# A change to a kernel

A Trainium2 kernel in raw Bass. Each change is traced through the code before it is run; then its result is given, and at the end why.

## The inputs

From the reference program:

~~~python
D_MODEL = 2048
BATCH = 1
SEQ = 256
DEPTH = 1
N_META = 16
BLOCK = 128
PAD = BLOCK - N_META
MIX_W = D_MODEL
GROUP_W = MIX_W // 4
SSM_W = GROUP_W
SSM_H = 16
SSM_G = SSM_W // SSM_H
SSM_P = 64
ML_HEADS = 4
ML_DH = GROUP_W // ML_HEADS
ML_CONV = 4
FX_HEADS = 4
FX_DH = GROUP_W // FX_HEADS
POOL_WINDOWS = (2, 4, 8, 16)
POOL_GW = GROUP_W // len(POOL_WINDOWS)
D_FF = 4 * D_MODEL
EPS = 1e-6
NEG = -1e30
IN_SPLIT = (SSM_W, GROUP_W, GROUP_W, GROUP_W, GROUP_W, ML_HEADS, ML_HEADS, GROUP_W, GROUP_W, GROUP_W, FX_HEADS, GROUP_W)
IN_COLS = sum(IN_SPLIT)
F32 = jnp.float32
_first_inputs = first_inputs
_narrow_inputs = first_inputs
DEPTH_2 = 2
MLA_HEADS = 8
MLA_NOPE_DIM = 128
MLA_ROPE_DIM = 64
MLA_V_DIM = 128
Q_LORA_RANK = 512
KV_LORA_RANK = 256
MLA_WIDTH = MLA_HEADS * MLA_V_DIM
RET_HEADS = 8
RET_QK_DIM = 128
RET_V_DIM = 128
RET_WIDTH = RET_HEADS * RET_V_DIM
RET_CHUNK = 128
MIX_WIDTH = MLA_WIDTH + RET_WIDTH
D_FF_2 = 4 * D_MODEL
Q_BLOCK = 128
def setup_inputs(seed=0):
    out = dict(first_inputs(seed))
    for name, value in second_inputs(seed + 1).items():
        if name != "x":
            out[name + "_2"] = value
    return out
def setup_inputs(seed=0):
    import zlib
    import numpy as np
    out = dict(_drawn_inputs(seed))
    spreads = {}
    factors = {'attn_norm_2': 8.0,
     'q_norm_2': 8.0,
     'kv_norm_2': 8.0,
     'w_uq_2': 4.157,
     'beta_attn_2': 64.0,
     'beta_ret_2': 8.0,
     'mlp_norm_2': 8.0,
     'final_norm_2': 7.726}
    for name, (base, spread) in spreads.items():
        noise = np.random.default_rng([zlib.crc32(name.encode()), seed]).standard_normal(out[name].shape)
        drawn = base * np.exp(spread * noise) if base else spread * noise
        out[name] = __import__('jax').numpy.asarray(drawn.astype(out[name].dtype))
    for name, factor in factors.items():
        out[name] = (out[name] * factor).astype(out[name].dtype)
    return out
~~~

## The kernel

This version passes the check below. Parts that the changes do not touch are left out, as marked.

~~~python
import math
from contextlib import ExitStack
import numpy as np
import concourse.bass as bass
from concourse import mybir
F32 = mybir.dt.float32
F32R = mybir.dt.float32r
I32 = mybir.dt.int32
ALU = mybir.AluOpType
ACT = mybir.ActivationFunctionType
AX = mybir.AxisListType
P = 128
D = 2048
KD = D // P
CHUNKS = D // 512
SEQ = 256
RT = SEQ // P
META = 16
L = META + SEQ
FF = 4 * D
EPS = 1e-6
# ... lines 22 to 28 left out
DH = 128
TAPS = 4
SSM_G, SSM_H, SSM_P = 32, 16, 64
ST = SSM_G * SSM_P // P
# ... lines 33 to 37 left out
W_IN2 = 4928
C_Q, C_KV, C_KR, C_RQ, C_RK, C_RV, C_RG = 0, 512, 768, 832, 1856, 2880, 3904
HEADS2 = 8
DN, DR = 128, 64
# ... lines 42 to 45 left out
V_PRE_MIX, V_PRE_FFN, V_LAM_RE, V_LAM_IM, V_LOG_DT, V_D, V_GLU_B, V_CONV, V_ML_G, V_POOL = (
    0, 16, 32, 48, 64, 80, 84, 92, 124, 128)
V_LAYER, V_PER_LAYER = 132, 54
V_ATTN, V_QN, V_KVN, V_BETA, V_MLP = 0, 16, 20, 22, 38
# ... lines 50 to 53 left out
def constants():
# ... lines 55 to 63 left out
    parts = dict(
        ident=np.eye(P),
        eps=np.full((P, 1), EPS),
# ... lines 67 to 73 left out
    at, place = 0, {}
# ... lines 75 to 78 left out
NORM = dict(ss=1, rsr=1, tr=8, trhi=8, xt=8)
STAGES = dict(
    first_norm=dict(ss=1, rsr=1, xn=2, tr=KD, trhi=KD, xt=KD), w_in1=dict(quad=10, tile=18, evA=36),
    w_out=dict(quad=5, half=1), post=dict(sq=RT, ssum=RT, ss=RT, mo0=CHUNKS, resid0=CHUNKS, resid=CHUNKS),
    pre_ffn=NORM, up=dict(quad=16, tile=48, uph=64, upd=64), down=dict(quad=16, sth=64, stl=64, half=1),
    col=dict(col=1), pre_attn=NORM, w_in2a=dict(quad=4, evA=4, evD=4, half=1),
# ... lines 85 to 92 stand in the diff
             5: (COL_MQ, T_MQ), 6: (COL_MQ + 512, T_MK), 7: (COL_PU, T_PU), 8: (COL_MQ + 1024, T_MV),
             9: (COL_MQ + 1536, T_MO)}
LAST = 9
def tiles_before(q):
    return 0 if q == 0 else 4 * (q - 1)
MIX_PANELS = [("mix", 0), ("glu", 0), ("glu", 1), ("mix", 1), ("glu", 2), ("glu", 3)] + [("mix", i) for i in range(2, 16)]
MIX_ORDER = (4, 5, 6, 7, 0, 1, 2, 3)
def mix_bank(r, n):
    return 4 * (n // 2) + 2 * r + n % 2
# ... lines 102 to 107 stand in the diff
class Steps:
    def __init__(self):
        self.n = {k: 0 for stage in STAGES.values() for k in stage}
        self.per_layer = {k: sum(STAGES[s].get(k, 0) for s in LAYER) for k in self.n}
        self.layer = None
    def stage(self, name):
        at = {}
        for k, steps in STAGES[name].items():
            n = self.n[k]
            at[k] = n if self.layer is None else self.layer * self.per_layer[k] + n
            self.n[k] = n + steps
        return at
    def peek(self, name):
        n = dict(self.n)
        at = self.stage(name)
        self.n = n
        return at
# ... lines 125 to 131 left out
def build(nc, A, out, place, n_const):
    with ExitStack() as ctx:
# ... lines 134 to 136 left out
        whi = sb("whi", [P, 2, 2048], F32R)
        wlo = sb("wlo", [P, 2, 2048], F32R)
        xT_at = -(-nc.sbuf_base // 32) * 32
        xT1 = sb("xT", [P, KD, 2, L], F32R)
        xT = xT1[:, :, :, :].rearrange("p k s t -> p (k s t)")[:, 0:KD * 2 * SEQ].rearrange(
            "p (k n) -> p k n", k=KD)
        under = nc.alloc_sbuf_tensor_at("under_xT", [P, KD * 2 * L], F32, offset=xT_at)
        stage_at = -(-nc.sbuf_base // 32) * 32
        stage = sb("stage", [P, 4, 2 * SEQ], F32R)
# ... lines 146 to 148 left out
        small = sb("small", [P, 2048])
        cst = sb("cst", [P, n_const])
        cols = sb("cols", [P, V_ALL])
        lcol = sb("lcol", [P, V_PER_LAYER])
        ss = sb("ss", [P, 24])
        ss_parts = ss[:, 16:24]
        rs = sb("rs", [P, 16])
        R_ATTN, R_Q, R_KV, R_MLA, R_FFN, R_POST = 0, 2, 4, 6, 8, 10
        ps = ctx.enter_context(nc.psum_tensor("ps", [P, 8, 512], F32))
        def const(name, rows=P):
            at, n = place[name]
            return cst[0:rows, at:at + n]
        ident = const("ident")
        eps = const("eps")
        select = const("select", HEADS1).rearrange("p (h n) -> p h n", h=HEADS1)
        def carve(mem, at, *shape):
            n = int(np.prod(shape))
            v = mem[:, at:at + n]
            if len(shape) == 2:
                return v.rearrange("p (a b) -> p a b", a=shape[0])
            if len(shape) == 3:
                return v.rearrange("p (a b c) -> p a b c", a=shape[0], b=shape[1])
            return v
        hT = carve(big, 0, FF // P, SEQ)
        pT = carve(big, 0, 36, L)
        WORK = 36 * L
# ... lines 175 to 179 left out
        zb = carve(big, WORK + 1024, 2, ST, 32)
# ... lines 181 to 203 left out
        FINE, COARSE = 16, L // 16
# ... lines 205 to 214 left out
        proj = carve(big, 0, RT, W_IN2)
        qn = carve(big, RT * W_IN2, RT, HEADS2, DN + DR)
        HW = RT * W_IN2 + RT * 1536
        qkT = carve(big, HW, 2, 512)
        soft = carve(big, HW + 1024, 2, 384)
        prob = carve(big, HW + 1792, 2, 384)
        probT = carve(big, HW + 2560, 2, 384)
        kv = carve(under, 4608, RT, HEADS2, 256)
        qrT = carve(small, 0, 2, SEQ)
        krT = carve(small, 512, SEQ)
# ... lines 225 to 230 stand in the diff
        pos_f = sb("pos_f", [P, RT])
        tq1, tq2 = carve(small, 1408, 8, 32), carve(small, 1664, 8, 32)
        up_lo = sb("up_lo", [P, 2, SEQ])
# ... lines 234 to 236 left out
        names = ["raw0", "raw1", "raw2", "raw3", "rawg0", "rawg1", "rawg2", "rawg3",
                 "ar", "bct", "bt", "bu", "bur", "col", "cols", "cpy", "ct", "cv1", "cv2", "dS", "em", "evA",
                 "evD", "evT", "fe", "fin", "fl", "fmix", "fn", "fp", "fsc", "ft", "fv", "fx", "g1", "g2",
                 "g3", "g4", "g5", "gel", "gn", "gsh", "gst", "hi", "hn", "ld_cst", "ld_dt", "dtr", "ld_gain", "ld_gb",
# ... lines 241 to 248 stand in the diff
            return ps[0:rows, bank, at:at + n]
        @block.sync
        def _(sp):
            st = Steps()
            def quad(Q, src, view, first=False):
                for u in range(4):
                    if not first:
                        sp.wait_ge(sig["lo"], 4 * Q + u - 3)
                    sp.dma_start(view(raw[:, u, :]), src(u)).then_inc(sig[f"raw{u}"], 16)
            def plain(width):
                return lambda slot: slot[:, 0:width]
            def tiled(k, width):
                return lambda slot: slot[:, 0:k * width].rearrange("p (k n) -> p k n", k=k)
# ... lines 262 to 265 left out
            def square(w, rows0, c0):
                return w[rows0:rows0 + 512, c0].rearrange("(k p) n -> p k n", p=P)
# ... lines 268 to 337 left out
            with sp.Fori(0, DEPTH2) as layer:
# ... lines 339 to 349 left out
                quad(st.stage("w_uq")["quad"], lambda u: w[u * P:u * P + P, :], plain(1536))
                w = of("w_ukv_2")
                quad(st.stage("w_ukv")["quad"], lambda u: w[(u % 2) * P:(u % 2) * P + P,
# ... lines 353 to 361 stand in the diff
                    st.stage(name)
                st.leave()
            for i in range(2 * RT):
                r, c = i // 2, slice(i % 2 * (D // 2), i % 2 * (D // 2) + D // 2)
                sp.wait_ge(sig["fin"], i + 1)
                sp.dma_start(out[0, r * P:(r + 1) * P, c], mo[:, r, c]).then_inc(sig["st_out"], 16)
            sp.wait_ge(sig["st_out"], 16 * 2 * RT)
        @block.tensor
        def _(pe):
            st = Steps()
            mm, tr = pe.matmul, pe.transpose
            def panel_rows(s, chunks, x_of, start, stop, at=0, bank_of=lambda r, n: 4 * r + n, free=None, half=False):
                for r in range(RT):
                    for part, w in ((0, whi), (0, wlo), (1, whi)):
                        for n, (c0, width) in enumerate(chunks):
                            bank = bank_of(r, n)
# ... lines 378 to 384 left out
            def xT_of(k):
                return lambda part, r: xT[:, k, part * SEQ + r * P:part * SEQ + (r + 1) * P]
            def need_panel(Q, u):
                pe.wait_ge(sig["lo"], 4 * Q + u + 1)
            def rows(name, ready=None, free=None, first=0, x_of=xT_of):
                at = st.stage(name)
                chunks = [(n * 512, 512) for n in range(4)]
                for k in range(KD):
                    need_panel(at["quad"], k)
                    if ready:
                        ready(k)
                    panel_rows(k % 2, chunks, x_of((first + k) % KD), k == 0, k == KD - 1, free=free if k == 0 else None,
                               half="half" in at and k == KD - 1).then_inc(sig["pan"], 1)
            def tile_banks(at, tile, ready):
                for b in range(KD // 2):
                    ready(b)
                    for j in range(2):
                        for r in range(RT):
                            last = tr(psum(b, P, at=SEQ * j + P * r), tile(2 * b + j, r), ident)
                    last.then_inc(sig["tr"], 1)
            def norm(name, resid):
                at = st.stage(name)
                tile_banks(at, lambda k, r: x[:, r, k * P:(k + 1) * P],
                           lambda b: pe.wait_ge(sig["resid"], resid["resid"] + b // 2 + 1))
                return at
            def tiles_left(at):
                return lambda r, n: pe.wait_ge(sig["xt"], at["xt"] + 4 * r + n + 1)
# ... lines 412 to 727 left out
            with pe.Fori(0, DEPTH2) as layer:
# ... lines 729 to 764 left out
                for k in range(4):
                    need_panel(at["quad"], k)
                    panel_rows(k % 2, [(0, 512), (512, 512), (1024, 512)],
                               lambda part, r: stage[:, k, part * SEQ + r * P:part * SEQ + (r + 1) * P],
                               k == 0, k == 3, bank_of=lambda r, n: Q_BANKS[r][n],
                               free=left_by_c if k == 0 else None, half=k == 3).then_inc(sig["pan"], 1)
                evq, at = at, st.stage("w_ukv")
                pe.wait_ge(sig["xt"], lora["xt"] + 3)
                def left_by_q(half):
                    def wait(r, n):
                        bank = 4 * r + 2 * half + n
# ... lines 776 to 778 left out
                for u in range(4):
                    half, k = divmod(u, 2)
                    need_panel(at["quad"], u)
                    panel_rows(u % 2, [(0, 512), (512, 512)], xT_of(k), k == 0, k == 1,
# ... lines 783 to 789 stand in the diff
                        pe.wait_ge(sig["evA"], evk["evA"] + 2)
                    if i == 8:
                        pe.wait_ge(sig["rope"], rope["rope"] + 2)
                    if i >= 2:
                        pe.wait_ge(sig["evT"], at["evT"] + (i if i >= 8 else i - 1))
# ... lines 795 to 810 left out
                def head_scores(i):
# ... lines 812 to 814 left out
                    if i >= 2:
                        pe.wait_ge(sig["dS"], at["dS"] + i - 1)
                    t = qkT[:, i % 2, :]
                    bank = 2 + i % 2
                    if i < 8:
                        mm(psum(bank, SEQ), t[:, SEQ:SEQ + P], t[:, 0:SEQ], start=True, stop=True)
                        last = mm(psum(bank, P, at=SEQ), t[:, SEQ + P:2 * SEQ], t[:, P:SEQ], start=True, stop=True)
                    else:
# ... lines 823 to 841 stand in the diff
                        v = [proj[:, r, C_RV + h * P:C_RV + (h + 1) * P] for r in range(RT)]
                    else:
# ... lines 844 to 856 stand in the diff
                    if 1 <= step < 17:
                        head_scores(step - 1)
                    if 2 <= step < 10:
                        head_values(step - 2)
                    if 11 <= step < 19:
# ... lines 862 to 877 stand in the diff
        @block.scalar
        def _(act):
            st = Steps()
            fn = act.activation
            def split(Q, u, width, used=True):
                act.wait_ge(sig[f"raw{u}"], 16 * (Q + 1))
                if used:
                    act.wait_ge(sig["pan"], 4 * Q + u - 1)
                act.copy(whi[:, u % 2, 0:width], raw[:, u, 0:width]).then_inc(sig["hi"], 1)
            def quad(Q, width, then={}, begun=0):
                for u in range(4):
                    if u >= begun:
                        split(Q, u, width)
                    if u + 1 in then:
                        then[u + 1]()
# ... lines 893 to 902 left out
            def norm_hi(at, gains, first=0, banks=range(KD // 2)):
                for b in banks:
                    act.wait_ge(sig["tr"], at["tr"] + b + 1)
                    for j in range(2):
                        k = (first + 2 * b + j) % KD
                        last = fn(xT[:, k, 0:SEQ], psum(b, SEQ, at=SEQ * j), ACT.Copy, scale=gains[:, k:k + 1])
                    last.then_inc(sig["trhi"], 1)
            def norm(name, gains, at_big, col):
                at = st.stage(name)
                def square(r):
                    fn(big[:, at_big + r * D:at_big + (r + 1) * D], x[:, r, :], ACT.Square,
                       accum_out=ss[:, col + r:col + r + 1])
                def scales():
                    square(1)
                    act.drain()
                    fn(rs[:, col:col + RT], ss[:, col:col + RT], ACT.Sqrt, scale=1.0 / D, bias=eps).then_inc(sig["ss"], 1)
                return at, square, {1: lambda: norm_hi(at, gains, banks=FIRST_BANKS),
                            2: lambda: (norm_hi(at, gains, banks=LAST_BANKS), square(0)), 3: scales}
# ... lines 921 to 924 left out
                Q, t0, u0 = at["quad"], at["tile"], at["upd"]
# ... lines 926 to 940 left out
            def down(last_tiles):
                at = st.stage("down")
                def four(i, between=None):
                    for u in range(4):
                        split(at["quad"] + i, u, D)
                        act.copy(stage[:, u, 0:SEQ], hT[:, bass.ds(i * 4 + u, 1), :].rearrange("p o n -> p (o n)"))\
                            .then_inc(sig["sth"], 1)
                        if u == 0 and between:
                            between()
                four(0, last_tiles)
                with act.Fori(1, STAGES["down"]["quad"]) as i:
                    four(i)
                return at
# ... lines 954 to 1181 left out
            with act.Fori(0, DEPTH2) as layer:
# ... lines 1183 to 1267 left out
                def decays(i):
                    if i >= 2:
                        act.wait_ge(sig["dS"], at["dS"] + i - 1)
                    fn(decay[:, i % 2, :], const("rel"), ACT.Exp, scale=LOG_GAMMA[i]).then_inc(sig["wr"], 1)
                def softmax(i):
                    m = i - 8
                    act.wait_ge(sig["nb"], at["nb"] + m + 1)
                    if m >= 2:
                        act.wait_ge(sig["xp"], at["xp"] + m - 1)
                    for r, (c0, c1) in enumerate(((0, P), (P, 384))):
# ... lines 1278 to 1324 stand in the diff
            fn(big[:, 4096:6144], x[:, 0, :], ACT.Square, accum_out=ss[:, 0:1])
            act.wait_ge(sig["resid"], st.n["resid"])
            fn(big[:, 6144:8192], x[:, 1, :], ACT.Square, accum_out=ss[:, 1:2])
            act.drain()
            fn(rs[:, 0:RT], ss[:, 0:RT], ACT.Sqrt, scale=1.0 / D, bias=eps).then_inc(sig["ss"], 1)
        @block.vector
        def _(dve):
            st = Steps()
            tt, ts, stt, copy = dve.tensor_tensor, dve.tensor_scalar, dve.scalar_tensor_tensor, dve.tensor_copy
            MUL, ADD, SUB = ALU.mult, ALU.add, ALU.subtract
            def split(Q, u, width):
                dve.wait_ge(sig["hi"], 4 * Q + u + 1)
                tt(wlo[:, u % 2, 0:width], raw[:, u, 0:width], whi[:, u % 2, 0:width].bitcast(F32), SUB).then_inc(sig["lo"], 1)
            def quad(Q, width, then={}, begun=0):
                for u in range(4):
                    if u >= begun:
                        split(Q, u, width)
                    if u + 1 in then:
                        then[u + 1]()
# ... lines 1344 to 1353 left out
            def norm_lo(at, gains, first=0, banks=range(KD // 2)):
                for b in banks:
                    dve.wait_ge(sig["trhi"], at["trhi"] + b + 1)
                    for j in range(2):
                        k = (first + 2 * b + j) % KD
                        last = stt(xT[:, k, SEQ:2 * SEQ], psum(b, SEQ, at=SEQ * j), gains[:, k:k + 1],
                                   xT[:, k, 0:SEQ].bitcast(F32), MUL, SUB)
                    last.then_inc(sig["xt"], 1)
# ... lines 1362 to 1414 left out
            def add_to_x(name, at, pan, scale=None):
                st.stage(name)
                for r in range(RT):
                    complete(r, at, pan)
                    for n in range(CHUNKS):
                        c = slice(n * 512, (n + 1) * 512)
                        if scale:
                            last = stt(x[:, r, c], psum(4 * r + n), scale(r), x[:, r, c], MUL, ADD)
                        else:
                            last = tt(x[:, r, c], x[:, r, c], psum(4 * r + n), ADD)
                        if r:
                            last.then_inc(sig["resid"], 1)
# ... lines 1427 to 1801 left out
            with dve.Fori(0, DEPTH2) as layer:
# ... lines 1803 to 1846 left out
                def q_rows():
                    dve.wait_ge(sig["pan"], 4 * q["quad"] + 4)
                    flat = qn[:, 1, :, :].rearrange("p h n -> p (h n)")
                    for bank in Q_LEAVE[1]:
                        n = Q_BANKS[1].index(bank)
                        ts(flat[:, n * 512:(n + 1) * 512], psum(bank), rs[:, R_Q + 1:R_Q + 2], None, MUL).then_inc(sig["evD"], 1)
                k = st.stage("w_ukv")
                quad(k["quad"], 1024, {1: q_rows})
                for half in range(2):
                    dve.wait_ge(sig["pan"], 4 * k["quad"] + 2 * half + 2)
                    for n in range(2):
                        ts(kv[:, 1, 4 * half + 2 * n:4 * half + 2 * n + 2, :].rearrange("p h n -> p (h n)"),
# ... lines 1859 to 1865 stand in the diff
                    bank = 2 + i % 2
                    s_ = soft[:, i % 2, :]
                    if i >= 2:
                        if i < 10:
                            dve.wait_ge(sig["vv"], at["vv"] + i - 1)
                        else:
                            dve.wait_ge(sig["pr"], at["pr"] + m - 1)
# ... lines 1873 to 1876 left out
                    else:
# ... lines 1878 to 1882 left out
                        ts(hl[:, m, 0:RT], hl[:, m, 6:6 + RT], -MLA_SCALE, None, MUL).then_inc(sig["nb"], 1)
                def weights(i):
                    m = i - 8
                    dve.wait_ge(sig["xp"], at["xp"] + m + 1)
                    if m >= 2:
# ... lines 1888 to 1916 stand in the diff
            dve.wait_ge(sig["ss"], st.n["ss"] + 1)
            dve.reciprocal(rs[:, 0:RT], rs[:, 0:RT])
            dve.wait_ge(sig["ld_gain"], 48)
            dve.drain()
            for r in range(RT):
                for c in (slice(0, D // 2), slice(D // 2, D)):
                    stt(mo[:, r, c], x[:, r, c], rs[:, r:r + 1], gain[:, c], MUL, MUL).then_inc(sig["fin"], 1)
        @block.gpsimd
        def _(pool):
            st = Steps()
            tt, ts = pool.tensor_tensor, pool.tensor_scalar
            MUL, ADD, SUB = ALU.mult, ALU.add, ALU.subtract
            with nc.allow_non_contiguous_dma(reason="vectors and small blocks"):
                first = P + 1
                pool.dma_start(cst[:, 0:first], A["constants"][:, 0:first]).then_inc(sig["ld_cst"], 16)
                for c, part in enumerate(("re", "im")):
                    b = A[f"ssm_b_{part}"].rearrange("o g p h -> (o g p) h").rearrange("(j q) h -> q j h", q=P)
                    pool.dma_start(load_b[:, c, :, :], b).then_inc(sig["ld_ssm"], 16)
                    cc = A[f"ssm_c_{part}"].rearrange("o g h p -> (o g h) p").rearrange("(a q) p -> q a p", q=P)
# ... lines 1936 to 2024 left out
                def add_first(at):
                    for n in range(CHUNKS):
                        pool.wait_ge(sig["mo0"], at["mo0"] + n + 1)
                        c = slice(n * 512, (n + 1) * 512)
                        tt(x[:, 0, c], x[:, 0, c], mo[:, 0, c], ADD).then_inc(sig["resid0"], 1)
# ... lines 2030 to 2033 left out
                add_first(at)
                pool.wait_ge(sig["resid"], CHUNKS)
# ... lines 2036 to 2041 stand in the diff
                    tt(t2, x2, sin, MUL)
                    pool.drain()
# ... lines 2044 to 2051 left out
                with pool.Fori(0, DEPTH2) as layer:
# ... lines 2053 to 2055 left out
                    first_panels("w_in2a")
                    b = st.stage("w_in2b")
                    for name in ("w_in2c", "lora_norm"):
# ... lines 2059 to 2065 stand in the diff
                    for r in range(RT):
                        rotate(proj[:, r, C_RQ:C_RV].rearrange("p (h n) -> p h n", h=16), 64,
                               wide(rcos, r, 16, 32, 64), wide(rsin, r, 16, 32, 64), t1, t2)
                        last = rotate(proj[:, r, C_KR:C_RQ].rearrange("p (h n) -> p h n", h=1), 32,
                                      wide(rcos, r, 1, 0, 32), wide(rsin, r, 1, 0, 32), t1[:, 0:1, 0:32], t2[:, 0:1, 0:32])
                    last.then_inc(sig["rope"], 1)
                    pool.wait_ge(sig["evA"], q["evA"] + 3)
                    pool.wait_ge(sig["evD"], q["evD"] + 3)
# ... lines 2074 to 2113 stand in the diff
                    for name in ("down", "add_ffn"):
                        st.stage(name)
                    st.leave()
                pool.wait_ge(sig["resid"], CHUNKS * (2 + 2 * DEPTH2 - 1))
# ... lines 2118 to 2122 left out
    for part in (PI_A, PI_B, PI_C):
# ... lines 2124 to 2145 left out
~~~

## The check

Each version is built for the chip and then run in the instruction-level simulator with its race detector on. The run must end, and the outputs must be finite and agree with the reference within bounds. A version can fail by a data race, a semaphore race, a deadlock, NaN or inf, wrong values, a read of memory that it has not written, or a refusal by the build. The simulator fills memory that was never written with NaN and refuses most reads of bytes that still belong to an earlier tile. The race detector takes semaphore waits and drains, with what follows from them, as order. Queue order serves between TensorE's matmuls and transposes, except in the row-tile case below; on another engine it does not order a compute instruction's write after an earlier compute instruction's read, whatever the distance. It also counts as data races, when nothing orders them, two engines on one PSUM bank and 32-partition quadrant, reads included; two matmuls from different row tiles of one tiling mode into one bank and quadrant; and two Pool instructions in which different Q7 cores both read or both write the same 16 partitions, the cores being counted from each operand's start partition. A wait on an engine's compute instruction covers its earlier compute instructions. Most reads of SBUF or PSUM bytes last written under another tensor's name are refused, padding included.

## Change 1, to the kernel above

~~~diff
--- before.py
+++ after.py
@@ -85,8 +85,9 @@
     w_in2b=dict(quad=4, evA=4, evD=4, half=1), w_in2c=dict(quad=2, evA=2, evD=2, half=1),
     lora_norm=dict(ss=1, rsr=1, tr=3, trhi=3, xt=3), w_uq=dict(quad=1, evA=3, evD=3, half=1),
     w_ukv=dict(quad=1, evA=4, evD=4), rope=dict(rope=2),
-    heads=dict(tT=16, evT=16, sc=16, wr=8, dS=16, nb=8, pr=8, xp=8, pt=8, vv=16, oo=16),
-    mixed=dict(gn=1, gsq=1, grc=1, ret=1, msum=1, mx=1, mla=1, tr=8, trhi=8, xt=8), w_o=dict(quad=4, half=1),
+    heads=dict(tT=16, evT=16, sc=16, wr=8, dS=16, nb=8, pr=8, xp=8, pt=8, vv=16, oo=8, om=8,
+               gn=1, gsq=1, grc=1, ret=4, rtr=4, rhi=4, rlo=4),
+    mixed=dict(mx=1, mla=1, tr=4, trhi=4, xt=4), w_o=dict(quad=4),
     add_o=dict(resid=CHUNKS), add_ffn=dict(resid=CHUNKS))
 U_STAGE, GATE_STAGE = 0, 1
 PROJECTED = {0: (COL_U, T_U), 2: (COL_FQ, T_FQ), 3: (COL_FQ + 512, T_FK), 4: (COL_FQ + 1024, T_FV),
@@ -102,6 +103,13 @@
 LAYER = ("col", "pre_attn", "w_in2a", "w_in2b", "w_in2c", "lora_norm", "w_uq", "w_ukv", "rope",
          "heads", "mixed", "w_o", "add_o", "pre_ffn", "up", "down", "add_ffn")
 FIRST_BANKS, LAST_BANKS = range(0, 4), range(4, 8)
+W_O_PANELS = [(0, "ret", 0), (0, "ret", 1), (1, "ret", 0), (1, "ret", 1),
+              (0, "mla", 0), (0, "mla", 1), (1, "mla", 0), (1, "mla", 1)]
+W_O_PANELS += [(c, kind, half) for c in (2, 3) for kind in ("ret", "mla") for half in (0, 1)]
+W_O_ROWS = dict(mla=0, ret=HEADS2 * P)
+W_O_TILE = dict(ret=0, mla=HEADS2)
+def values_bank(i):
+    return 6 if i == 14 else 7
 LATENT_BANKS = (2, 3, 7)
 Q_BANKS = ((2, 3, 0), (6, 4, 5))
 Q_LEAVE = ((0, 2, 3), (4, 5, 6))
@@ -225,6 +233,8 @@
         decay = carve(small, 768, 2, SEQ)
         hl = sb("hl", [P, 8, 8])
         gstat = carve(small, 1344, 4, 16)
+        moments = carve(small, 1920, 16, 2)
+        stats6 = carve(small, 1952, RT, 6)
         rope_cs = sb("rope_cs", [P, 4 * 96])
         rcos, rsin = [carve(rope_cs, RT * 96 * i, RT, 96) for i in range(2)]
         top_row = carve(rope_cs, 0, L)
@@ -241,8 +251,8 @@
                  "ld_pos", "ld_pw", "ld_rows", "ld_ssm", "ld_x", "ld_xm", "ld_xr", "lo", "mix", "mlx", "msc", "g3f", "fxs", "fxl", "pxs", "pxl", "sxs", "sxl", "mxs", "mxl",
                  "msq", "mst", "mtr", "mx", "nb", "nh", "nv", "oo", "pan", "pl", "pm", "pr", "prm_a", "prm_b",
                  "pt", "pw", "resid", "rope", "rot", "rota", "sc", "sg", "sm", "ss", "st_out", "sth", "stl",
-                 "tT", "tr", "trhi", "upd", "uph", "vev", "vtr", "vv", "wm", "wr", "xn", "xp",
-                 "xt", "gsq", "grc", "ret", "msum", "mla", "half", "rsr", "tile", "sq", "ssum", "yps", "yst", "yt", "prm_c", "s5rot", "yev", "ld_x1", "ld_cst2", "evG", "ld_rows2", "zeros", "cpy2", "rawh0", "rawh1", "rawh2", "rawh3", "xmn", "mo0", "resid0", "zb", "zs"]
+                 "tT", "tr", "trhi", "upd", "uph", "vev", "vtr", "vv", "om", "rtr", "rhi", "rlo", "wm", "wr", "xn", "xp",
+                 "xt", "gsq", "grc", "ret", "mla", "half", "rsr", "tile", "sq", "ssum", "yps", "yst", "yt", "prm_c", "s5rot", "yev", "ld_x1", "ld_cst2", "evG", "ld_rows2", "zeros", "cpy2", "rawh0", "rawh1", "rawh2", "rawh3", "xmn", "mo0", "resid0", "zb", "zs"]
         sig = {n: ctx.enter_context(nc.semaphore(n)) for n in names}
         block = ctx.enter_context(nc.Block())
         def psum(bank, n=512, rows=P, at=0):
@@ -353,9 +363,11 @@
                                                      (u // 2) * 1024:(u // 2) * 1024 + 1024], plain(1024))
                 w = of("w_o_2")
                 Q = st.stage("w_o")["quad"]
-                for part, rows0 in ((0, HEADS2 * P), (1, 0)):
-                    with sp.Fori(0, 2) as i:
-                        quad(Q + 2 * part + i, lambda u: w[bass.ds(i * 512 + rows0 + u * P, P), :], plain(D))
+                for g in range(4):
+                    def block_of(u):
+                        c, kind, half = W_O_PANELS[4 * g + u]
+                        return square(w, W_O_ROWS[kind] + 512 * half, slice(512 * c, 512 * c + 512))
+                    quad(Q + g, block_of, tiled(4, 512))
                 mlp(of("w_up_2"), of("w_down_2"))
                 for name in ("col", "pre_attn", "lora_norm", "rope", "heads", "mixed", "add_o", "pre_ffn",
                              "add_ffn"):
@@ -783,7 +795,7 @@
                                bank_of=lambda r, n: 4 * r + 2 * half + n,
                                free=left_by_q(half) if k == 0 else None).then_inc(sig["pan"], 1)
                 evk, rope = at, st.stage("rope")
-                at = st.stage("heads")
+                heads = at = st.stage("heads")
                 def head_transposes(i):
                     if i == 0:
                         pe.wait_ge(sig["rope"], rope["rope"] + 1)
@@ -823,19 +835,19 @@
                         for r, c0 in ((0, 0), (1, P)):
                             keys = (r + 1) * P
                             mm(psum(bank, keys, at=c0), t[:, r * P:(r + 1) * P], t[:, SEQ:SEQ + keys], start=True, stop=False)
-                            last = mm(psum(bank, keys, at=c0), qrT[0:DR, i % 2, r * P:(r + 1) * P], krT[0:DR, 0:keys],
+                            last = mm(psum(bank, keys, at=c0), qrT[:, i % 2, r * P:(r + 1) * P], krT[:, 0:keys],
                                       start=False, stop=True)
                     last.then_inc(sig["sc"], 1)
                 def prob_transposes(i):
                     m = i - 8
                     pe.wait_ge(sig["pr"], at["pr"] + m + 1)
-                    if m >= 2:
-                        pe.wait_ge(sig["pt"], at["pt"] + m - 1)
+                    if m:
+                        pe.wait_ge(sig["pt"], at["pt"] + m)
                     for b in range(3):
-                        last = tr(psum(4 + i % 2, P, at=b * P), prob[:, i % 2, b * P:(b + 1) * P], ident)
+                        last = tr(psum(4, P, at=b * P), prob[:, i % 2, b * P:(b + 1) * P], ident)
                     last.then_inc(sig["xp"], 1)
                 def head_values(i):
-                    h = i % 8
+                    h, bank = i % 8, values_bank(i)
                     if i < 8:
                         pe.wait_ge(sig["dS"], at["dS"] + i + 1)
                         p = soft[:, i % 2, :]
@@ -844,13 +856,44 @@
                         pe.wait_ge(sig["pt"], at["pt"] + i - 8 + 1)
                         p = probT[:, i % 2, :]
                         v = [kv[:, r, h, DN:2 * DN] for r in range(RT)]
-                    if i:
+                    if i == 0:
+                        pe.wait_ge(sig["evD"], evk["evD"] + 4)
+                    elif i <= 8:
                         pe.wait_ge(sig["oo"], at["oo"] + i)
                     else:
-                        pe.wait_ge(sig["evD"], evk["evD"] + 4)
-                    mm(psum(7, P), p[:, 0:P], v[0], start=True, stop=True)
-                    mm(psum(7, P, at=P), p[:, P:SEQ], v[0], start=True, stop=False)
-                    mm(psum(7, P, at=P), p[:, SEQ:384], v[1], start=False, stop=True).then_inc(sig["vv"], 1)
+                        pe.wait_ge(sig["om"], at["om"] + min(i - 8, 6))
+                    mm(psum(bank, P), p[:, 0:P], v[0], start=True, stop=True)
+                    mm(psum(bank, P, at=P), p[:, P:SEQ], v[0], start=True, stop=False)
+                    mm(psum(bank, P, at=P), p[:, SEQ:384], v[1], start=False, stop=True).then_inc(sig["vv"], 1)
+                def retention_transposes(p):
+                    pe.wait_ge(sig["ret"], at["ret"] + p + 1)
+                    if p:
+                        pe.wait_ge(sig["rlo"], at["rlo"] + p)
+                    for j in range(2):
+                        c = C_RQ + (2 * p + j) * P
+                        for r in range(RT):
+                            last = tr(psum(5, P, at=SEQ * j + P * r), proj[:, r, c:c + P], ident)
+                    last.then_inc(sig["rtr"], 1)
+                mixed, w_o = st.peek("mixed"), st.peek("w_o")
+                def w_o_panel(n, kks=range(4)):
+                    c, kind, half = W_O_PANELS[n]
+                    if kks[0] == 0:
+                        need_panel(w_o["quad"], n)
+                        if n < 2:
+                            pe.wait_ge(sig["rlo"], heads["rlo"] + 2 * n + 2)
+                        if n == 2:
+                            pe.wait_ge(sig["dS"], heads["dS"] + 16)
+                        if kind == "mla":
+                            pe.wait_ge(sig["xt"], mixed["xt"] + 2 * half + 2)
+                    for r in range(RT):
+                        for kk in kks:
+                            k = W_O_TILE[kind] + 4 * half + kk
+                            for part, w in ((0, whi), (0, wlo), (1, whi)):
+                                last = mm(psum(2 * c + r), xT_of(k)(part, r), w[:, n % 2, kk * 512:kk * 512 + 512],
+                                          start=kind == "ret" and half == kk == part == 0 and w is whi,
+                                          stop=kind == "mla" and half == 1 and kk == 3 and part == 1)
+                    if kks[-1] == 3:
+                        last.then_inc(sig["pan"], 1)
                 for step in range(16 + 4):
                     if step < 16:
                         head_transposes(step)
@@ -862,16 +905,37 @@
                         prob_transposes(step - 3)
                     if 12 <= step:
                         head_values(step - 4)
+                    if 12 <= step < 16:
+                        retention_transposes(step - 12)
+                    if step >= 16:
+                        w_o_panel((step - 16) // 2, range(2) if step % 2 == 0 else range(2, 4))
                 at = st.stage("mixed")
-                def mixer(b):
-                    if b == 0:
-                        pe.wait_ge(sig["ret"], at["ret"] + 1)
-                    if b == 4:
-                        pe.wait_ge(sig["mla"], at["mla"] + 1)
-                tile_banks(at, lambda k, r: qn[:, r, k - 8, 0:DN] if k >= 8 else
-                           proj[:, r, C_RQ + k * P:C_RQ + (k + 1) * P], mixer)
-                rows("w_o", free=tiles_left(at), first=8)
-                at = norm("pre_ffn", st.stage("add_o"))
+                st.stage("w_o")
+                def mla_transposes():
+                    pe.wait_ge(sig["mla"], at["mla"] + 1)
+                    for b in range(4):
+                        for j in range(2):
+                            for r in range(RT):
+                                last = tr(psum(4 + b, P, at=SEQ * j + P * r), qn[:, r, 2 * b + j, 0:DN], ident)
+                        last.then_inc(sig["tr"], 1)
+                w_o_panel(2)
+                mla_transposes()
+                added = st.stage("add_o")["resid"]
+                at = st.stage("pre_ffn")
+                def x_transposes(b):
+                    pe.wait_ge(sig["resid"], added + b // 2 + 1)
+                    for j in range(2):
+                        for r in range(RT):
+                            k = 2 * b + j
+                            last = tr(psum(b, P, at=SEQ * j + P * r), x[:, r, k * P:(k + 1) * P], ident)
+                    last.then_inc(sig["tr"], 1)
+                for n in range(3, len(W_O_PANELS)):
+                    if n == 15:
+                        for b in range(6):
+                            x_transposes(b)
+                    w_o_panel(n)
+                for b in range(6, 8):
+                    x_transposes(b)
                 down(up(at))
                 st.stage("add_ffn")
                 st.leave()
@@ -1278,47 +1342,66 @@
                         last = fn(prob[:, i % 2, c0:c1], soft[:, i % 2, c0:c1], ACT.Exp, scale=MLA_SCALE,
                                   bias=hl[:, m, r:r + 1], accum_out=hl[:, m, 2 + r:3 + r])
                     last.then_inc(sig["pr"], 1)
-                def head_out(i):
-                    h = i % 8
-                    act.wait_ge(sig["vv"], at["vv"] + i + 1)
-                    o = psum(7, SEQ).rearrange("p (r n) -> p r n", r=RT)
-                    if i < 8:
-                        last = act.copy(proj[:, :, C_RQ + h * P:C_RQ + (h + 1) * P], o)
-                    else:
-                        act.wait_ge(sig["pt"], at["pt"] + i - 8 + 1)
-                        for r in range(RT):
-                            fn(proj[:, r, C_RK + h * P:C_RK + (h + 1) * P], o[:, r, :], ACT.Square,
-                               scale=hl[:, h, 4 + r:5 + r], accum_out=gstat[:, 3, 8 * r + h:8 * r + h + 1])
-                            last = fn(qn[:, r, h, 0:DN], o[:, r, :], ACT.Copy, scale=hl[:, h, 4 + r:5 + r])
-                    last.then_inc(sig["oo"], 1)
+                def retention_out(h):
+                    act.wait_ge(sig["vv"], at["vv"] + h + 1)
+                    act.copy(proj[:, :, C_RQ + h * P:C_RQ + (h + 1) * P],
+                             psum(values_bank(h), SEQ).rearrange("p (r n) -> p r n", r=RT)).then_inc(sig["oo"], 1)
+                def retention_hi(p):
+                    act.wait_ge(sig["rtr"], at["rtr"] + p + 1)
+                    for h in (2 * p, 2 * p + 1):
+                        last = fn(xT[:, h, 0:SEQ], psum(5, SEQ, at=SEQ * (h % 2)), ACT.Copy,
+                                  scale=lcol[:, V_BETA + HEADS2 + h:V_BETA + HEADS2 + h + 1])
+                    last.then_inc(sig["rhi"], 1)
                 for step in range(16 + 4):
                     if step < 16:
                         transposed(step)
                     if 1 <= step < 9:
                         decays(step - 1)
                     if 2 <= step < 10:
-                        head_out(step - 2)
+                        retention_out(step - 2)
+                    if step == 5:
+                        split(w_o["quad"], 0, D)
+                    if step == 10:
+                        act.wait_ge(sig["gn"], at["gn"] + 1)
+                        fn(gstat[:, 2, :], moments[:, :, 1], ACT.Sqrt, bias=eps).then_inc(sig["gsq"], 1)
+                    if 13 <= step < 17:
+                        retention_hi(step - 13)
                     if 10 <= step < 18:
                         softmax(step - 2)
-                    if 12 <= step:
-                        head_out(step - 4)
-                    if step == 16:
-                        act.wait_ge(sig["gn"], mixed["gn"] + 1)
-                        fn(gstat[:, 2, :], gstat[:, 1, :], ACT.Sqrt, scale=1.0 / P, bias=eps).then_inc(sig["gsq"], 1)
-                    if step == 18:
-                        split(w_o["quad"], 0, D)
-                mixed, at = st.stage("mixed"), st.stage("w_o")
-                def mixed_hi():
-                    act.wait_ge(sig["msum"], mixed["msum"] + 1)
+                    if step == 14:
+                        split(w_o["quad"], 1, D)
+                heads, mixed, at = at, st.stage("mixed"), st.stage("w_o")
+                def w_o_split(n):
+                    split(at["quad"] + n // 4, n % 4, D)
+                def mla_scales():
+                    act.wait_ge(sig["om"], heads["om"] + HEADS2)
+                    for r in range(RT):
+                        fn(proj[:, r, C_RK:C_RV].rearrange("p (h n) -> p h n", h=HEADS2), qn[:, r, :, 0:DN], ACT.Square,
+                           accum_out=ss[:, R_MLA + r:R_MLA + r + 1])
+                    act.drain()
                     fn(rs[:, R_MLA:R_MLA + RT], ss[:, R_MLA:R_MLA + RT], ACT.Sqrt, scale=1.0 / (HEADS2 * DN), bias=eps)\
                         .then_inc(sig["mx"], 1)
-                    norm_hi(mixed, lcol[:, V_BETA:V_BETA + KD], first=8)
-                quad(at["quad"], D, {1: mixed_hi}, begun=1)
-                with act.Fori(1, 4) as i:
-                    quad(at["quad"] + i, D)
+                def mla_hi():
+                    for b in range(4):
+                        act.wait_ge(sig["tr"], mixed["tr"] + b + 1)
+                        for h in (2 * b, 2 * b + 1):
+                            last = fn(xT[:, HEADS2 + h, 0:SEQ], psum(4 + b, SEQ, at=SEQ * (h % 2)), ACT.Copy,
+                                      scale=lcol[:, V_BETA + h:V_BETA + h + 1])
+                        last.then_inc(sig["trhi"], 1)
+                w_o_split(2)
+                mla_scales()
+                w_o_split(3)
+                w_o_split(4)
+                mla_hi()
+                for n in range(5, len(W_O_PANELS)):
+                    w_o_split(n)
+                w_o_done = 4 * at["quad"] + len(W_O_PANELS)
                 st.stage("add_o")
                 pre, _, then = norm("pre_ffn", lcol[:, V_MLP:V_MLP + KD], 12288, R_FFN)
-                down(up(then))
+                def first_hi():
+                    act.wait_ge(sig["pan"], w_o_done)
+                    norm_hi(pre, lcol[:, V_MLP:V_MLP + KD], banks=FIRST_BANKS)
+                down(up({**then, 1: first_hi}))
                 st.stage("add_ffn")
                 st.leave()
             act.wait_ge(sig["resid"], st.n["resid"] - CHUNKS + 1)
@@ -1859,7 +1942,7 @@
                            psum(4 + 2 * half + n), rs[:, R_KV + 1:R_KV + 2], None, MUL).then_inc(sig["evD"], 1)
                 st.stage("rope")
                 at = st.stage("heads")
-                mixed = st.peek("mixed")
+                w_o = st.peek("w_o")
                 def scores(i):
                     m = i - 8
                     dve.wait_ge(sig["sc"], at["sc"] + i + 1)
@@ -1888,29 +1971,81 @@
                         dve.wait_ge(sig["vv"], at["vv"] + i - 1)
                     dve.reciprocal(hl[:, m, 4:4 + RT], hl[:, m, 2:2 + RT])
                     copy(probT[:, i % 2, :], psum(4 + i % 2, 384)).then_inc(sig["pt"], 1)
-                for step in range(16 + 4):
+                def moments_of(h):
+                    dve.wait_ge(sig["oo"], at["oo"] + h + 1)
+                    for r in range(RT):
+                        dve.bn_stats(stats6[:, r, :], proj[:, r, C_RQ + h * P:C_RQ + (h + 1) * P])
+                    dve.drain()
+                    for r in range(RT):
+                        last = dve.bn_aggr(moments[:, 8 * r + h, :], stats6[:, r, :])
+                    dve.drain()
+                    return last
+                def retention_lo(p):
+                    dve.wait_ge(sig["rhi"], at["rhi"] + p + 1)
+                    for h in (2 * p, 2 * p + 1):
+                        last = stt(xT[:, h, SEQ:2 * SEQ], psum(5, SEQ, at=SEQ * (h % 2)),
+                                   lcol[:, V_BETA + HEADS2 + h:V_BETA + HEADS2 + h + 1], xT[:, h, 0:SEQ].bitcast(F32), MUL, SUB)
+                    last.then_inc(sig["rlo"], 1)
+                def mla_out(i):
+                    h = i % 8
+                    dve.wait_ge(sig["vv"], at["vv"] + i + 1)
+                    o = psum(values_bank(i), SEQ).rearrange("p (r n) -> p r n", r=RT)
+                    for r in range(RT):
+                        last = ts(qn[:, r, h, 0:DN], o[:, r, :], hl[:, h, 4 + r:5 + r], None, MUL)
+                    last.then_inc(sig["om"], 1)
+                for step in range(16 + 5):
+                    if 13 <= step:
+                        mla_out(step - 5)
+                    if step == 10:
+                        moments_of(7).then_inc(sig["gn"], 1)
                     if 1 <= step < 17:
                         scores(step - 1)
+                    if 3 <= step < 10:
+                        moments_of(step - 3)
+                    if step == 6:
+                        split(w_o["quad"], 0, D)
+                    if step == 10:
+                        dve.wait_ge(sig["gsq"], at["gsq"] + 1)
+                        dve.reciprocal(gstat[:, 2, :], gstat[:, 2, :]).then_inc(sig["grc"], 1)
                     if 11 <= step < 19:
                         weights(step - 3)
-                    if step == 17:
-                        dve.wait_ge(sig["gsq"], mixed["gsq"] + 1)
-                        dve.reciprocal(gstat[:, 2, :], gstat[:, 2, :]).then_inc(sig["grc"], 1)
-                mixed, heads, at = st.stage("mixed"), at, st.stage("w_o")
-                split(at["quad"], 0, D)
-                dve.wait_ge(sig["oo"], heads["oo"] + 16)
-                dve.tensor_reduce(ss[:, R_MLA:R_MLA + RT], gstat[:, 3, :].rearrange("p (r h) -> p r h", r=RT), AX.X, ADD)\
-                    .then_inc(sig["msum"], 1)
+                    if 13 <= step < 17:
+                        retention_lo(step - 13)
+                    if step == 15:
+                        split(w_o["quad"], 1, D)
+                    if step == 19:
+                        split(w_o["quad"], 2, D)
+                mixed, at = st.stage("mixed"), st.stage("w_o")
+                def w_o_split(n):
+                    split(at["quad"] + n // 4, n % 4, D)
+                def mla_lo():
+                    for b in range(4):
+                        dve.wait_ge(sig["trhi"], mixed["trhi"] + b + 1)
+                        for h in (2 * b, 2 * b + 1):
+                            last = stt(xT[:, HEADS2 + h, SEQ:2 * SEQ], psum(4 + b, SEQ, at=SEQ * (h % 2)),
+                                       lcol[:, V_BETA + h:V_BETA + h + 1], xT[:, HEADS2 + h, 0:SEQ].bitcast(F32), MUL, SUB)
+                        last.then_inc(sig["xt"], 1)
+                def add_columns(c):
+                    dve.wait_ge(sig["pan"], 4 * at["quad"] + (6, 8, 12, 16)[c])
+                    cc = slice(512 * c, 512 * c + 512)
+                    for r in range(RT):
+                        last = tt(x[:, r, cc], x[:, r, cc], psum(2 * c + r), ADD)
+                    last.then_inc(sig["resid"], 1)
                 dve.wait_ge(sig["mx"], mixed["mx"] + 1)
                 dve.reciprocal(rs[:, R_MLA:R_MLA + RT], rs[:, R_MLA:R_MLA + RT])
                 dve.drain()
                 for r in range(RT):
                     last = ts(qn[:, r, :, 0:DN], qn[:, r, :, 0:DN], rs[:, R_MLA + r:R_MLA + r + 1], None, MUL)
                 last.then_inc(sig["mla"], 1)
-                quad(at["quad"], D, {1: lambda: norm_lo(mixed, lcol[:, V_BETA:V_BETA + KD], first=8)}, begun=1)
-                with dve.Fori(1, 4) as i:
-                    quad(at["quad"] + i, D)
-                add_to_x("add_o", at, 4 * at["quad"] + 16)
+                w_o_split(3)
+                w_o_split(4)
+                mla_lo()
+                for n in range(5, len(W_O_PANELS)):
+                    w_o_split(n)
+                    if n in (7, 9, 13):
+                        add_columns((7, 9, 13).index(n))
+                add_columns(3)
+                st.stage("add_o")
                 at = down(up(norm("pre_ffn", lcol[:, V_MLP:V_MLP + KD], R_FFN, 2, "up")))
                 add_to_x("add_ffn", at, 4 * at["quad"] + 64, ffn_scale)
                 st.leave()
@@ -2036,6 +2171,9 @@
                 gains(A["g_post_ffn"])
                 st.stage("down")
                 add_first(st.stage("post"))
+                pool.wait_ge(sig["resid"], 2 * CHUNKS)
+                pool.memset(small[DR:P, 0:3 * SEQ], 0.0)
+                pool.drain()
                 def rotate(head, half, cos, sin, t1, t2):
                     x1, x2 = head[..., 0:half], head[..., half:2 * half]
                     tt(t1, x1, sin, MUL)
@@ -2059,7 +2197,7 @@
                         st.stage(name)
                     q = st.stage("w_uq")
                     st.stage("w_ukv")
-                    rope, heads, mixed = st.stage("rope"), st.stage("heads"), st.stage("mixed")
+                    rope, heads = st.stage("rope"), st.stage("heads")
                     pool.wait_ge(sig["evA"], b["evA"] + 2)
                     pool.wait_ge(sig["evD"], b["evD"] + 2)
                     t1, t2 = carve(big, HW, 16, 64), carve(big, HW + 1024, 16, 64)
@@ -2074,40 +2212,17 @@
                     for r in range(RT):
                         last = rotate(qn[:, r, :, DN:DN + DR], 32, wide(rcos, r, 8, 0, 32), wide(rsin, r, 8, 0, 32), tq1, tq2)
                     last.then_inc(sig["rope"], 1)
-                    pool.wait_ge(sig["oo"], heads["oo"] + 8)
-                    ret = proj[:, :, C_RQ:C_RK].rearrange("p r (h n) -> p r h n", h=HEADS2)
-                    sq = proj[:, :, C_RV:C_RG].rearrange("p r (h n) -> p r h n", h=HEADS2)
-                    heads8 = lambda i, r: gstat[:, i, 8 * r:8 * r + 8]
-                    over = lambda v: v.unsqueeze(2).to_broadcast([P, HEADS2, P])
-                    def totals(dst):
-                        n = P // 4
-                        while n:
-                            pool.drain()
-                            to = sq[:, :, :, 0:n] if n > 1 else dst
-                            last = tt(to, sq[:, :, :, 0:n], sq[:, :, :, n:2 * n], ADD)
-                            n //= 2
-                        return last
-                    means, variances = (gstat[:, i, :].rearrange("p (r h n) -> p r h n", r=RT, n=1) for i in range(2))
-                    tt(sq[:, :, :, 0:64], ret[:, :, :, 0:64], ret[:, :, :, 64:P], ADD)
-                    totals(means)
-                    pool.drain()
-                    ts(gstat[:, 0, :], gstat[:, 0, :], 1.0 / P, None, MUL)
-                    pool.drain()
-                    for r in range(RT):
-                        tt(ret[:, r, :, :], ret[:, r, :, :], over(heads8(0, r)), SUB)
-                    pool.drain()
-                    for r in range(RT):
-                        tt(sq[:, r, :, :], ret[:, r, :, :], ret[:, r, :, :], MUL)
-                    pool.drain()
-                    tt(sq[:, :, :, 0:64], sq[:, :, :, 0:64], sq[:, :, :, 64:P], ADD)
-                    totals(variances).then_inc(sig["gn"], 1)
-                    for r in range(RT):
-                        tt(proj[:, r, C_RQ:C_RK], proj[:, r, C_RQ:C_RK], proj[:, r, C_RG:W_IN2], MUL)
-                    pool.drain()
-                    pool.wait_ge(sig["grc"], mixed["grc"] + 1)
-                    for r in range(RT):
-                        last = tt(ret[:, r, :, :], ret[:, r, :, :], over(heads8(2, r)), MUL)
-                    last.then_inc(sig["ret"], 1)
+                    pool.wait_ge(sig["grc"], heads["grc"] + 1)
+                    for p in range(4):
+                        for h in (2 * p, 2 * p + 1):
+                            for r in range(RT):
+                                y, i = proj[:, r, C_RQ + h * P:C_RQ + (h + 1) * P], 8 * r + h
+                                ts(y, y, moments[:, i, 0:1], gstat[:, 2, i:i + 1], SUB, MUL)
+                        pool.drain()
+                        c = slice(C_RQ + 2 * p * P, C_RQ + 2 * (p + 1) * P)
+                        g = slice(C_RG + 2 * p * P, C_RG + 2 * (p + 1) * P)
+                        tt(proj[:, :, c], proj[:, :, c], proj[:, :, g], MUL).then_inc(sig["ret"], 1)
+                    st.stage("mixed")
                     for name in ("w_o", "add_o", "pre_ffn"):
                         st.stage(name)
                     first_panels("up")
~~~

### Trace

1. The hunks in order.
 - STAGES: `oo=8`, new `om=8`, `gn/gsq/grc` and `ret=4`, `rtr/rhi/rlo=4` under heads; `mixed` drops to tr/trhi/xt=4.
 - Tables: `W_O_PANELS` and `values_bank` (bank 6 for i=14, else 7).
 - `small`: `moments` and `stats6` at 1920 and 1952.
 - Names: `msum` out, `om/rtr/rhi/rlo` in.
 - Sync: w_o is loaded as 16 square blocks.
 - PE: rope scores over 128 rows; `prob_transposes` moves to bank 4 alone; `retention_transposes` uses bank 5; w_o panels use banks 2c+r; mla transposes use banks 4..7; x transposes use banks 0..7.
 - ACT: `retention_out`, `retention_hi`, early splits, `mla_scales`, `mla_hi`, `first_hi`.
 - DVE: `moments_of`, `retention_lo`, `mla_out`, splits, `add_columns`.
 - Pool: memset of `small[DR:P, 0:768]`; normalisation in four pairs.

2. Space. `moments` is 16*2=32 words, 1920..1951, after `tq2` (1664..1919). `stats6` is 2*6=12 words, 1952..1963, below 2048. Neither overlaps `gstat` at 1344..1407 or `decay` at 768..1279. This closes.

3. Do 128-row rope matmuls read bytes nobody wrote? `qrT` covers 0..511 and `krT` 512..767, together the 768 columns zeroed by `pool.memset(small[DR:P, 0:3 * SEQ], 0.0)`. The memset is drained, and Pool's later rope increment orders it before PE's heads. Whether another user dirties those rows between layers stands in left-out lines. The printed users of `small` lie above 768.

4. Values banks. PE `head_values(8)` waits `oo`+8, so bank 7 is left by head 7. Head 9 waits `om`+1. Head 14 writes bank 6 with `om`+6. Head 15 writes bank 7 and also waits `om`+6, meaning mla_out(13) has read bank 7; head 14 was in bank 6. The min(…,6) therefore suffices.

5. Deadlock check. DVE step 13 starts with mla_out(8), waiting vv 9, given by PE step 12. PE step 13 needs `om`+1 for head_values(9), given by it. PE retention_transposes(3) at step 15 waits `rlo`+3, from DVE step 15; DVE before that needs vv 11, sc 15 and xp 5, all issued by PE earlier in step 15 or before. ACT retention_hi(0) at step 13 needs `rtr` 1 from PE step 12, which needs `ret` 1 from Pool, `grc` from DVE step 10 and `gsq` from ACT step 10; `gn` comes from DVE at step 10 before scores(9). No cycle appears.

6. Early splits. ACT split(0) at step 5 needs pan 4Q-1, met by w_ukv panels. split(1) needs 4Q. split(2) needs 4Q+1, from panel 0 finished at PE step 17. DVE takes 0, 1, 2 at steps 6, 15, 19, each after ACT's `hi`. Panels 2 and 3 follow the same alternation of two slots.

7. Accumulation in w_o. Banks 0,1 hold c=0, started by panel 0 and closed by panel 5; banks 2,3 hold c=1, panels 2,3,6,7. `add_columns` waits pan 6, 8, 12, 16, which match the last panels. `start` is true only at kk=0, half=0, first part, once per bank. Panel 2 waits dS 16, so the score banks are free. This closes.

8. Now the bank of `prob_transposes`. The new write is `tr(psum(4, P, at=b * P), prob[:, i % 2, ...], ident)` for every i. The gate is now `if m: pe.wait_ge(sig["pt"], at["pt"] + m)`, a single buffer in bank 4. Who reads it? DVE `weights(i)` stands as context: `copy(probT[:, i % 2, :], psum(4 + i % 2, 384)).then_inc(sig["pt"], 1)`. For i=8 it reads bank 4, correct. For i=9 it reads bank 5, while PE wrote head 9's probabilities to bank 4. Likewise i=11, 13, 15.

9. Is that read of bank 5 ordered with the new user of bank 5? PE step 12 issues prob_transposes(9) (waits pt 1, gives xp 2), head_values(8) (waits pt 1, already met, and `oo` 8), then retention_transposes(0), which writes `psum(5, P, at=SEQ * j + P * r)`. Its only waits are `ret`+1; p=0 has no `rlo` wait. `ret` 1 comes from Pool after `grc`, which DVE gives at step 10.
 DVE weights(9) runs at DVE step 12, after that `grc`, with its start gated by xp 2. Its completion is signalled by pt 2. PE first waits pt 2 at prob_transposes(10), step 13, after the retention writes. Nothing orders the DVE read of bank 5 before or after the PE write of bank 5. Both cover columns 0..383, all partitions. Even disjoint columns would conflict, because the Trainium skill's PSUM page makes the bank and quadrant the unit of collision between engines.

10. Could some other edge close it? ACT's `retention_hi(0)` waits `rtr` 1 and reads bank 5; DVE's `retention_lo(0)` waits `rhi` 1 at step 13, after weights(9). Neither puts a wait in front of weights(9). The left-out line after `if m >= 2` in weights belongs to a vv wait that m=1 does not take. ACT reading bank 5 in retention_hi(0) is also unordered with the DVE read, as softmax and `rhi` carry no pt. The pair repeats: weights(11) at DVE step 14 against retention_transposes(2) at PE step 14, where `rlo` 2 comes from DVE step 14 after weights(11), so that pair is ordered; the first pair is not.

11. Values are also wrong: probT for heads 9, 11, 13, 15 takes retention transposes or old projection rows. The output comparison comes after the run, and finite wrong data lies behind the race.

12. Remaining places. `mla_transposes` uses banks 4..7 after `mla`, which follows all `om` and, through panel 1, `rlo` 4. `first_hi` waits for all w_o panels before overwriting `xT`. x transposes 0..5 before panel 15 use banks 0..5, left by add_columns(0..2) through `resid` b//2+1; banks 6,7 wait `resid` 4. These close. Pool's `ts` with two [P,1] fp32 pointers has matching dtypes.

13. Weighing: two faults share one line. The unordered PE write and DVE read of bank 5 at head 9 is in the synchronisation itself, independent of timing, and is met in the middle of the first layer. The wrong values would show only at the end. The forecast is a data race on PSUM bank 5, with wrong values as the second fault.

Verdict before the run: it fails with a data race (chance of passing: 3 in 100).

### Result

The version failed with a data race.

~~~text
PsumBankConflict: PSUM bank conflict (core 0): DVE READ(ps) and the earlier PE WRITE(ps) both use PSUM bank 5, partitions 0-31, and nothing orders them: the earlier instruction is PE instruction #7384 and engine DVE is only synchronized with PE instructions through #7377.
Prior Instruction I-6207 :  PE Matmult out=[dt.float32@ps_set+2944:[[4096, 128], [1, 128]]] in=[dt.float32@cst_set:[[2177, 128], [1, 128]], dt.float32@big_set+5888:[[16384, 128], [1, 128]]] start_tensor_calc=True stop_tensor_calc=True is_transpose=True tile_size=(128, 128) tile_position=(0, 0)  update:S[rtr]++1
Current Instruction I-11279 : DVE TensorCopy out=[dt.float32@big_set+15872:[[16384, 128], [1, 384]]] in=[dt.float32@ps_set+2560:[[4096, 128], [1, 384]]]  update:S[pt]++1
~~~

## Trying a fix

Steps 8 and 9 found this fault. Prior I-6207 is the PE transpose counted on `rtr` in bank 5; current I-11279 is the DVE `copy` counted on `pt`, whose input offset 2560 is 5 * 512. The copy must read bank 4, where `prob_transposes` now writes.

~~~diff
--- before.py
+++ after.py
@@ -1971,5 +1971,5 @@
                         dve.wait_ge(sig["vv"], at["vv"] + i - 1)
                     dve.reciprocal(hl[:, m, 4:4 + RT], hl[:, m, 2:2 + RT])
-                    copy(probT[:, i % 2, :], psum(4 + i % 2, 384)).then_inc(sig["pt"], 1)
+                    copy(probT[:, i % 2, :], psum(4, 384)).then_inc(sig["pt"], 1)
                 def moments_of(h):
                     dve.wait_ge(sig["oo"], at["oo"] + h + 1)
~~~

Every head's weights now come from bank 4: `xp` orders the copy after its transposes, and `pt` + m holds the next ones until it is done. Bank 5 passes only between `rtr`, `rhi` and `rlo`. No count or space changes, and the waits recounted over steps 11 to 19 form no cycle. The risk is a fault the early stop hid, such as rows 64 to 127 of `small` being reused in left-out lines, or the new panel order. Chance of passing: 77 in 100.

The patched version passed the check.

The run confirms that bank 4 throughout closes the conflict and that the outputs agree; the patched version was not run on a chip. The patch cures the fault and gives up none of the change. The forecast's "Bank 5 passes only between `rtr`, `rhi` and `rlo`" holds for the head steps alone: `mla_transposes` and later panels also write bank 5. Its worry about left-out users of `small` was a guess; the run met no such fault.

## Why change 1 failed

The change moved `prob_transposes` to bank 4 and left the copy at `4 + i % 2`, so the copy of head 9 reads bank 5 with no order against `retention_transposes(0)`. The reported write covers columns 384 to 511 and the read 0 to 383; that pair conflicts by the checker's bank and quadrant rule, which the Trainium skill's PSUM page also gives for the chip. Before the change the transposes and the copy both alternated over `4 + i % 2`, and no other printed PE write used bank 5 during the head steps.

A chip would be harmed. By that page an overlap in time raises `PSUM_COLLISION` and mostly gives the reader wrong data, and even without overlap odd heads take the wrong bank (not run).

The trace in hindsight. Steps 8 and 9 decided it, and the message confirms the pair at head 9.

Step 10 is wrong in one phrase: "The left-out line after `if m >= 2`". That line is printed as context in the change: `dve.wait_ge(sig["vv"], at["vv"] + i - 1)`. Its conclusion that m=1 skips the wait is right.

Steps 4 and 7 hold, with `om`+6 and the `pan` waits 6, 8, 12, 16. Step 3 left open whether another user writes the zeroed rows between layers. The printed code does not settle that, but the patched version kept the memset as it was and passed. The wrong values of step 11 were not seen in a run, since the race ended it first; the patched version agrees with the reference because its copy reads bank 4.

To carry over. When a change moves a PSUM producer to one fixed bank and reuses the freed bank, compare every consumer's bank expression with the producer's for an odd and an even trip, then look for a wait between the old reader and the new writer.
